# A change to a kernel

A Trainium2 kernel in Tile. Each change is traced through the code before it is run; then its result is given, and at the end why.

## The reference

~~~python
import math
import jax, jax.numpy as jnp
from jax import lax
import numpy as np
D_MODEL = 1024
BATCH = 1
SEQ = 1024
DEPTH = 2
N_A_LAYERS = DEPTH // 2
N_B_LAYERS = DEPTH - N_A_LAYERS
RET_HEADS = 4
RET_QK_DIM = D_MODEL // RET_HEADS
RET_V_DIM = 2 * RET_QK_DIM
RET_CHUNK = 128
DIFF_HEAD_DIM = 64
DIFF_HEADS = D_MODEL // (2 * DIFF_HEAD_DIM)
Q_BLOCK = 128
D_FF = ((8 * D_MODEL // 3 + 127) // 128) * 128
CONV_WIDTH = 3
ROPE_BASE = 10000.0
EPS = 1e-6
kernel_name = "yoco_retention_diffattn_convffn"
def rms_norm(x, g=None):
    xf = x.astype(jnp.float32)
    y = xf * lax.rsqrt(jnp.mean(xf * xf, axis=-1, keepdims=True) + EPS)
    if g is not None:
        y = y * g.astype(jnp.float32)
    return y.astype(x.dtype)
def rotary(x, pos):
    half = x.shape[-1] // 2
    inv = 1.0 / (ROPE_BASE ** jnp.linspace(0.0, 1.0, half, dtype=jnp.float32))
    ang = pos.astype(jnp.float32)[:, None] * inv[None, :]
    cos = jnp.cos(ang)[None, :, None, :]
    sin = jnp.sin(ang)[None, :, None, :]
    xf = x.astype(jnp.float32)
    x1, x2 = xf[..., :half], xf[..., half:]
    return jnp.concatenate([x1 * cos - x2 * sin, x1 * sin + x2 * cos], axis=-1).astype(x.dtype)
def retention(xn, w_in, w_out):
    B, S, _ = xn.shape
    H, dk, dv, C = RET_HEADS, RET_QK_DIM, RET_V_DIM, RET_CHUNK
    dt = xn.dtype
    proj = xn @ w_in
    q, k, v, g = jnp.split(proj, [H * dk, 2 * H * dk, 2 * H * dk + H * dv], axis=-1)
    pos = jnp.arange(S)
    q = rotary(q.reshape(B, S, H, dk), pos)
    k = rotary(k.reshape(B, S, H, dk), pos) * (dk ** -0.5)
    v = v.reshape(B, S, H, dv)
    log_gamma = jnp.log1p(-jnp.power(2.0, -5.0 - jnp.arange(H, dtype=jnp.float32)))
    idx = jnp.arange(C, dtype=jnp.float32)
    rel = idx[:, None] - idx[None, :]
    decay_mask = jnp.where(rel[None] >= 0,
                           jnp.exp(log_gamma[:, None, None] * jnp.maximum(rel, 0.0)[None]),
                           0.0).astype(dt)
    q_decay = jnp.exp(log_gamma[None, :] * (idx[:, None] + 1.0)).astype(dt)
    k_decay = jnp.exp(log_gamma[None, :] * (C - 1.0 - idx[:, None])).astype(dt)
    chunk_decay = jnp.exp(log_gamma * C).astype(dt)
    n = S // C
    def to_chunks(t):
        return jnp.moveaxis(t.reshape(B, n, C, H, t.shape[-1]), 1, 0)
    def step(state, qkv):
        qc, kc, vc = qkv
        s = jnp.einsum('bihd,bjhd->bhij', qc, kc) * decay_mask[None]
        inner = jnp.einsum('bhij,bjhe->bihe', s, vc)
        cross = jnp.einsum('bihd,bhde->bihe', qc * q_decay[None, :, :, None], state)
        new_state = (state * chunk_decay[None, :, None, None]
                     + jnp.einsum('bjhd,bjhe->bhde', kc * k_decay[None, :, :, None], vc))
        return new_state, inner + cross
    state0 = jnp.zeros((B, H, dk, dv), dt)
    _, out = lax.scan(step, state0, (to_chunks(q), to_chunks(k), to_chunks(v)))
    out = jnp.moveaxis(out, 0, 1).reshape(B, S, H, dv)
    out = rms_norm(out).reshape(B, S, H * dv)
    return (jax.nn.silu(g) * out) @ w_out
def diff_attention(xn, k_sh, v_sh, w_q, lam_params, subln_g, w_out, lambda_init):
    B, S, _ = xn.shape
    H, d = DIFF_HEADS, DIFF_HEAD_DIM
    q = (xn @ w_q).reshape(B, S, H, 2, d) * (d ** -0.5)
    nb = S // Q_BLOCK
    q_blocks = jnp.moveaxis(q.reshape(B, nb, Q_BLOCK, H, 2, d), 1, 0)
    lp = lam_params.astype(jnp.float32)
    lam = jnp.exp(jnp.sum(lp[0] * lp[1])) - jnp.exp(jnp.sum(lp[2] * lp[3])) + lambda_init
    kpos = jnp.arange(S)
    def block(args):
        i, qb = args
        qpos = i * Q_BLOCK + jnp.arange(Q_BLOCK)
        s = jnp.einsum('bqhcd,bkhcd->bhcqk', qb, k_sh).astype(jnp.float32)
        s = jnp.where(kpos[None, :] <= qpos[:, None], s, -jnp.inf)
        p = jax.nn.softmax(s, axis=-1)
        a = p[:, :, 0] - lam * p[:, :, 1]
        return jnp.einsum('bhqk,bkhe->bqhe', a.astype(v_sh.dtype), v_sh)
    o = lax.map(block, (jnp.arange(nb), q_blocks))
    o = jnp.moveaxis(o, 0, 1).reshape(B, S, H, 2 * d)
    o = rms_norm(o, subln_g) * (1.0 - lambda_init)
    return o.reshape(B, S, H * 2 * d) @ w_out
def conv_ffn(xn, w_up, conv_w, conv_b, w_down):
    S = xn.shape[1]
    h = xn @ w_up
    hp = jnp.pad(h, ((0, 0), (CONV_WIDTH - 1, 0), (0, 0)))
    hc = conv_b
    for j in range(CONV_WIDTH):
        hc = hc + hp[:, j:j + S] * conv_w[j]
    g, u = jnp.split(hc, 2, axis=-1)
    return (jax.nn.silu(g) * u) @ w_down
def setup_inputs(seed: int = 0) -> dict:
    key = jax.random.key(seed)
    ks = jax.random.split(key, 24)
    D, F = D_MODEL, D_FF
    ret_in = 2 * RET_HEADS * RET_QK_DIM + 2 * RET_HEADS * RET_V_DIM
    ret_v = RET_HEADS * RET_V_DIM
    diff_w = DIFF_HEADS * 2 * DIFF_HEAD_DIM
    def w(k, shape, fan_in):
        return jax.random.normal(k, shape, jnp.float32) * (fan_in ** -0.5)
    def gain(k, shape):
        return 1.0 + 0.02 * jax.random.normal(k, shape, jnp.float32)
    return {
        "x": jax.random.normal(ks[0], (BATCH, SEQ, D), jnp.float32),
        "a_norm_pre": gain(ks[1], (N_A_LAYERS, D)),
        "a_norm_post": gain(ks[2], (N_A_LAYERS, D)),
        "a_w_in": w(ks[3], (N_A_LAYERS, D, ret_in), D),
        "a_w_out": w(ks[4], (N_A_LAYERS, ret_v, D), ret_v),
        "kv_norm": gain(ks[5], (D,)),
        "w_kv": w(ks[6], (D, 2 * diff_w), D),
        "b_norm_pre": gain(ks[7], (N_B_LAYERS, D)),
        "b_norm_post": gain(ks[8], (N_B_LAYERS, D)),
        "b_w_q": w(ks[9], (N_B_LAYERS, D, diff_w), D),
        "b_lambda": 0.1 * jax.random.normal(ks[10], (N_B_LAYERS, 4, DIFF_HEAD_DIM), jnp.float32),
        "b_subln": gain(ks[11], (N_B_LAYERS, 2 * DIFF_HEAD_DIM)),
        "b_w_out": w(ks[12], (N_B_LAYERS, diff_w, D), diff_w),
        "ffn_norm_pre": gain(ks[13], (DEPTH, D)),
        "ffn_norm_post": gain(ks[14], (DEPTH, D)),
        "ffn_w_up": w(ks[15], (DEPTH, D, 2 * F), D),
        "ffn_conv_w": w(ks[16], (DEPTH, CONV_WIDTH, 2 * F), CONV_WIDTH),
        "ffn_conv_b": 0.02 * jax.random.normal(ks[17], (DEPTH, 2 * F), jnp.float32),
        "ffn_w_down": w(ks[18], (DEPTH, F, D), F),
    }
def reference(x, a_norm_pre, a_norm_post, a_w_in, a_w_out, kv_norm, w_kv,
              b_norm_pre, b_norm_post, b_w_q, b_lambda, b_subln, b_w_out,
              ffn_norm_pre, ffn_norm_post, ffn_w_up, ffn_conv_w, ffn_conv_b, ffn_w_down):
    B, S, _ = x.shape
    H, d = DIFF_HEADS, DIFF_HEAD_DIM
    k_sh = None
    v_sh = None
    for layer in range(DEPTH):
        if layer < N_A_LAYERS:
            i = layer
            h = retention(rms_norm(x, a_norm_pre[i]), a_w_in[i], a_w_out[i])
            x = x + rms_norm(h, a_norm_post[i])
        else:
            i = layer - N_A_LAYERS
            if i == 0:
                kv = rms_norm(x, kv_norm) @ w_kv
                k_flat, v_flat = jnp.split(kv, 2, axis=-1)
                k_sh = k_flat.reshape(B, S, H, 2, d)
                v_sh = v_flat.reshape(B, S, H, 2 * d)
            lambda_init = 0.8 - 0.6 * math.exp(-0.3 * layer)
            h = diff_attention(rms_norm(x, b_norm_pre[i]), k_sh, v_sh, b_w_q[i],
                               b_lambda[i], b_subln[i], b_w_out[i], lambda_init)
            x = x + rms_norm(h, b_norm_post[i])
        h = conv_ffn(rms_norm(x, ffn_norm_pre[layer]), ffn_w_up[layer],
                     ffn_conv_w[layer], ffn_conv_b[layer], ffn_w_down[layer])
        x = x + rms_norm(h, ffn_norm_post[layer])
    return x
_drawn_inputs = setup_inputs
def setup_inputs(seed=0):
    import zlib
    import numpy as np
    out = dict(_drawn_inputs(seed))
    spreads = {}
    factors = {'kv_norm': 3.107,
     'b_norm_pre': 4.824,
     'b_norm_post': 17.367,
     'b_subln': 13.553,
     'ffn_norm_post': 3.043}
    for name, (base, spread) in spreads.items():
        noise = np.random.default_rng([zlib.crc32(name.encode()), seed]).standard_normal(out[name].shape)
        drawn = base * np.exp(spread * noise) if base else spread * noise
        out[name] = __import__('jax').numpy.asarray(drawn.astype(out[name].dtype))
    for name, factor in factors.items():
        out[name] = (out[name] * factor).astype(out[name].dtype)
    return out
~~~

## The kernel

This version passes the check below. Parts that the changes do not touch are left out, as marked.

~~~python
import math
from contextlib import ExitStack
from functools import partial
import numpy as np
import concourse.bass as bass
import concourse.tile as tile
from concourse import mybir
from concourse.masks import make_identity
from concourse._compat import with_exitstack
F32 = mybir.dt.float32
F32R = mybir.dt.float32r
BF16 = mybir.dt.bfloat16
AF = mybir.ActivationFunctionType
ALU = mybir.AluOpType
AX = mybir.AxisListType
PSUM = bass.MemoryType.PSUM
DRAM = bass.MemoryType.DRAM
P = 128
S = 1024
D = 1024
NK = D // P
NS = S // P
RH = 4
DK = 256
DV = 512
CH = 512
NJ = CH // P
DH = 8
FF = 2816
NF = FF // P
NE = RH * DV // P
EPS = 1e-6
LAMBDA_INIT = 0.8 - 0.6 * math.exp(-0.3 * 1)
NEG = -1.0e30
N_BESIDE = 4
ORDERED = {mybir.EngineType.Pool, mybir.EngineType.Activation, mybir.EngineType.DVE}
def group_sizes(n):
    rest = n - 3
    return [1] * (rest % 2) + [2] * (rest // 2) + [3]
@with_exitstack
def trunk(ctx: ExitStack, tc: tile.TileContext, A, out, dbg=None):
    nc = tc.nc
    const = ctx.enter_context(tc.tile_pool(name="const", bufs=1))
    dram = ctx.enter_context(tc.tile_pool(name="dram", bufs=1, space=DRAM))
    rawp = ctx.enter_context(tc.tile_pool(name="rawp", bufs=2))
    small = ctx.enter_context(tc.tile_pool(name="small", bufs=4))
    xta = ExitStack()
    xtp = xta.enter_context(tc.tile_pool(name="xta", bufs=1))
    ident = const.tile([P, P], F32, name="ident")
    make_identity(nc, ident)
    mhalf = const.tile([P, 1], F32, name="mhalf")
    nc.vector.memset(mhalf, -0.5)
    gains4 = const.tile([P, 4, NK], F32, name="gains4")
# ... lines 54 to 58 left out
    def open_junk(pool, n):
        junk[0] = pool.tile([P, n], BF16, name="junk")
    def new_xt(pool):
        xh = [pool.tile([P, NK, 512], F32R, name=f"xh{c}", tag=f"xh{c}") for c in range(2)]
        xl = [pool.tile([P, NK, 512], F32R, name=f"xl{c}", tag=f"xl{c}") for c in range(2)]
        return xh, xl
    def load_raw(src):
        raw = rawp.tile([P, 1024], F32, name="raw")
        nc.sync.dma_start(out=raw, in_=src)
        return raw
    def split_to(hi, lo, src):
        nc.scalar.activation(out=hi, in_=src, func=AF.Copy)
        nc.vector.tensor_tensor(out=lo, in0=src, in1=hi.bitcast(F32), op=ALU.subtract)
    def load_w(pool, src, gain=None):
        raw = load_raw(src)
        if gain is not None:
            n = 1024 // gain.shape[1]
            v = raw.rearrange("p (k n) -> p k n", n=n)
            nc.gpsimd.tensor_tensor(out=v, in0=v, in1=gain.unsqueeze(2).broadcast_to([P, gain.shape[1], n]),
                                    op=ALU.mult)
        hl = pool.tile([P, 2, 1024], F32R, name="hl", tag="hl")
        split_to(hl[:, 0, :], hl[:, 1, :], raw)
        return hl
    def mm3(out, sh, sl, mh, ml, start, stop):
        nc.tensor.matmul(out, sh, mh, start=start, stop=False)
        nc.tensor.matmul(out, sh, ml, start=False, stop=False)
        nc.tensor.matmul(out, sl, mh, start=False, stop=stop)
    def rstd(ss, eps):
        r = small.tile([P, 1], F32, name="rstd")
        nc.gpsimd.tensor_scalar(out=r, in0=ss, scalar1=1.0, scalar2=eps, op0=ALU.mult, op1=ALU.add)
        nc.gpsimd.tensor_tensor(out=r, in0=r, in1=mhalf, op=ALU.pow)
        return r
    def mean_square(src, n, to=None):
        ss = small.tile([P, 1], F32, name="ss")
        nc.scalar.activation(out=junk[0][:, :src.shape[1]] if to is None else to, in_=src, func=AF.Square, scale=1.0 / math.sqrt(n), accum_out=ss)
        return ss
    def load_gain(pool, name, src):
        g = pool.tile([P, D], F32, name=name, tag=name)
        nc.sync.dma_start(out=g, in_=src.partition_broadcast(P))
        return g
    def transposed(psp, xn):
        ps = psp.tile([P, NK, P], F32, name="ps")
        for k in range(NK):
            nc.tensor.transpose(ps[:, k, :], xn[:, k * P:(k + 1) * P], ident)
        return ps
    def into_xt(ps, sb, xt):
        xh, xl = xt
        c, b = divmod(sb, 4)
        cols = slice(b * P, (b + 1) * P)
        split_to(xh[c][:, :, cols], xl[c][:, :, cols], ps)
    def finish(mm, add, pool, psp, gpost, x_old, x_new, xt, order=tuple(range(NS))):
        live = {}
        def load(sb):
            live["old", sb] = pool.tile([P, D], F32, name="xold", tag="w4")
            nc.sync.dma_start(out=live["old", sb], in_=x_old[sb])
        def at(t):
            return order[t] if 0 <= t < NS else None
        def power(key, sb):
            live[key, sb] = rstd(live.pop((key, sb)), EPS)
        def scale(sb):
            hs, t = live.pop(("hs", sb))
            nc.vector.scalar_tensor_tensor(out=t, in0=hs, scalar=live.pop(("r", sb)), in1=gpost,
                                           op0=ALU.mult, op1=ALU.mult)
            live["t", sb] = t
        def residual(sb, eng):
            t = live["t", sb]
            eng.tensor_tensor(out=t, in0=t, in1=live.pop(("old", sb)), op=ALU.add)
            if xt is None:
                nc.sync.dma_start(out=x_new[sb], in_=t)
        load(order[0])
        turned = None
        for t in range(NS + 3):
            if at(t + 1) is not None:
                load(at(t + 1))
            a, c = at(t - 1), at(t - 2) if xt is not None else None
            with tc.manual_schedule(engines=ORDERED):
                if turned is not None:
                    into_xt(*turned, xt)
                    turned = None
                if a is not None:
                    live["hs", a] = add(a, None)
                    live["r", a] = mean_square(live["hs", a][0], D)
                if c is not None:
                    live["q", c] = mean_square(live["t", c], D)
                    nc.scalar.dma_start(out=x_new[c], in_=live["t", c])
                if a is not None:
                    power("r", a)
                if c is not None:
                    power("q", c)
                if a is not None:
                    scale(a)
                if c is not None:
                    xh = live["xh", c] = pool.tile([P, D], F32, name="xhn", tag="w4")
                    nc.scalar.activation(out=xh, in_=live.pop(("t", c)), func=AF.Copy, scale=live.pop(("q", c)))
                if a is not None:
                    residual(a, nc.vector if t in (NS, NS - 1) and xt is None or t == NS else nc.gpsimd)
            if xt is None and t == NS - 1:
                break
            if t < NS:
# ... lines 158 to 160 left out
            d = at(t - 3)
            if xt is not None and d is not None:
                turned = transposed(psp, live.pop(("xh", d))), d
        if turned is not None:
            into_xt(*turned, xt)
        if xt is None:
# ... lines 167 to 171 left out
            r = small.tile([P, 1], F32, name="rstd")
# ... lines 173 to 182 left out
    def scratch(name):
        return [dram.tile([P, D], F32, name=f"{name}{sb}") for sb in range(NS)]
    def proj_t(ps, w, xt, halves=(0, 1)):
        xh, xl = xt
        for c in halves:
            for k in range(NK):
                ws = slice(k * P, (k + 1) * P)
                mm3(ps[:, c * 512:(c + 1) * 512], w[:, 0, ws], w[:, 1, ws], xh[c][:, k, :], xl[c][:, k, :],
                    k == 0, k == NK - 1)
    def proj_v(ps, wpair, xt, sb):
        xh, xl = xt
        c, b = divmod(sb, 4)
        xs = slice(b * P, (b + 1) * P)
        for k in range(NK):
            w = wpair[k // 4]
            ws = slice((k % 4) * 256, (k % 4 + 1) * 256)
            mm3(ps, xh[c][:, k, xs], xl[c][:, k, xs], w[:, 0, ws], w[:, 1, ws], k == 0, k == NK - 1)
# ... lines 200 to 202 left out
    o_ret = [dram.tile([4, P, NS, P], F32, name=f"oret{h}") for h in range(RH)]
    o_dif = scratch("odif")
    ps_pool = ExitStack()
    psp = ps_pool.enter_context(tc.tile_pool(name="ps", bufs=4, space=PSUM, reuse_waits="tile"))
    xt = new_xt(xtp)
    with ExitStack() as p1:
        hlp = p1.enter_context(tc.tile_pool(name="hlp1", bufs=3, reuse_waits="tile"))
        vpool = p1.enter_context(tc.tile_pool(name="vpool", bufs=1, reuse_waits="tile"))
        def v_tiles():
            return [[vpool.tile([P, NJ, DV], F32R, name=f"v{n}{c}") for c in range(2)] for n in "hl"]
        def v_weights(h, half):
            return [load_w(hlp, A["w_v"][2 * h + half, kh]) for kh in range(2)]
        def v_split(v, half, c, ps):
            cols = slice(half * 256, (half + 1) * 256)
            split_to(v[0][c][:, :, cols], v[1][c][:, :, cols], ps)
        def project_v(h, v, half):
            w = v_weights(h, half)
            for c in range(2):
                ps = psp.tile([P, NJ, 256], F32, name="ps")
                for j in range(NJ):
                    proj_v(ps[:, j, :], w, xt, c * NJ + j)
                v_split(v, half, c, ps)
        v0 = v_tiles()
        with tc.tile_pool(name="p0", bufs=3, side="right") as p0:
            open_junk(p0, D)
            xs = {}
            def load_x(sb):
                xs[sb] = p0.tile([P, D], F32, name="xn")
                nc.sync.dma_start(out=xs[sb], in_=x_in[sb])
            def first_norm(sb):
                xh = p0.tile([P, D], F32, name="xhn", bufs=2)
                xn = xs.pop(sb)
                r = rstd(mean_square(xn, D), EPS)
                nc.vector.scalar_tensor_tensor(out=xh, in0=xn, scalar=r, in1=gpre, op0=ALU.mult, op1=ALU.mult)
                into_xt(transposed(psp, xh), sb, xt)
# ... lines 238 to 243 left out
            for sb in range(NS):
# ... lines 245 to 249 left out
                if j == 0:
                    ps = psp.tile([P, NJ, 256], F32, name="ps")
# ... lines 252 to 254 left out
        tmp = p1.enter_context(tc.tile_pool(name="tmp1", bufs=5, reuse_waits="tile"))
        qkp = p1.enter_context(tc.tile_pool(name="qkp", bufs=1, reuse_waits="tile"))
        cos = qkp.tile([P, S], F32, name="cos")
        sin = qkp.tile([P, S], F32, name="sin")
        def rope(off, ps):
            hi = qkp.tile([P, 2, S], F32R, name=f"qk{off}h")
            lo = qkp.tile([P, 2, S], F32R, name=f"qk{off}l")
            for c in range(2):
                cs = slice(c * 512, (c + 1) * 512)
                for d, (f0, f1, op) in enumerate(((cos, sin, ALU.subtract), (sin, cos, ALU.add))):
                    a = tmp.tile([P, 512], F32, name="t2", tag="t2")
                    b = tmp.tile([P, 512], F32, name="t2", tag="t2")
# ... lines 267 to 271 left out
        def project_qk(h, off):
            ps = []
            for d in range(2):
                w = load_w(hlp, A["w_t"][off + 2 * h + d])
                if h == 0 and off == 0 and d == 1:
                    load_tables()
                ps.append(psp.tile([P, S], F32, name="ps"))
                proj_t(ps[d], w, xt)
            return rope(off, ps)
        rt = p1.enter_context(tc.tile_pool(name="rt", bufs=1, reuse_waits="tile"))
        tri = rt.tile([P, CH], BF16, name="tri")
        tabs = rt.tile([P, 3, NJ, RH], F32, name="tabs")
        identr = rt.tile([P, P], F32R, name="identr")
        def load_tables():
            nc.sync.dma_start(out=cos, in_=A["cos"])
            nc.sync.dma_start(out=sin, in_=A["sin"])
            traw = tmp.tile([P, CH], F32, name="t2", tag="t2")
            nc.sync.dma_start(out=traw, in_=A["tri"])
            nc.vector.tensor_copy(out=tri, in_=traw)
            nc.sync.dma_start(out=tabs, in_=A["tabs"])
            nc.vector.tensor_copy(out=identr, in_=ident)
        def scores(h, q, k, c):
            spots = ((0, 0, 0), (0, 512, 1), (1, 0, 2), (0, 896, 3))
            ps = [psp.tile([P, 1024], F32, name="ps") for _ in range(2)]
# ... lines 296 to 303 left out
            for t, o, j in spots:
                n = CH - j * P
                pt = rt.tile([P, 2, n], F32R, name=f"pt{j}")
                a = tmp.tile([P, 512], F32, name="t2", tag="t2")
# ... lines 308 to 313 left out
        def k_natural(h, k):
            kn = []
            for d in range(2):
                ps = psp.tile([P, NJ, P], F32, name="ps")
# ... lines 318 to 321 left out
                t = rt.tile([P, 2, NJ, P], F32R, name=f"kn{d}")
                for j in range(NJ):
                    sc = tabs[:, 1, j, h:h + 1]
                    nc.scalar.activation(out=t[:, 0, j, :], in_=ps[:, j, :], func=AF.Copy, scale=sc)
                    nc.vector.scalar_tensor_tensor(out=t[:, 1, j, :], in0=ps[:, j, :], scalar=sc,
                                                   in1=t[:, 0, j, :].bitcast(F32),
# ... lines 328 to 330 left out
        def make_state(kn, vh, vl):
            st = rt.tile([P, 2, 2, DV], F32R, name="state")
            ps = psp.tile([P, 2, DV], F32, name="ps")
            for d in range(2):
                for j in range(NJ):
                    mm3(ps[:, d, :], kn[d][:, 0, j, :], kn[d][:, 1, j, :], vh[0][:, j, :], vl[0][:, j, :],
                        j == 0, j == NJ - 1)
            split_to(st[:, 0], st[:, 1], ps)
            return st
        def outputs(h, c, pt, vh, vl, q, st):
            for pair in range(2):
                ps = psp.tile([P, 2, DV], F32, name="ps")
                for u in range(2):
                    i = 2 * pair + u
                    for j in range(i + 1):
                        isl = slice((i - j) * P, (i - j + 1) * P)
                        mm3(ps[:, u, :], pt[j][:, 0, isl], pt[j][:, 1, isl], vh[c][:, j, :], vl[c][:, j, :],
                            j == 0, st is None and j == i)
                    if st is not None:
                        qs = slice(c * CH + i * P, c * CH + (i + 1) * P)
                        for d in range(2):
                            mm3(ps[:, u, :], q[0][:, d, qs], q[1][:, d, qs], st[:, 0, d, :], st[:, 1, d, :],
                                False, d == 1)
                for u in range(2):
                    i = 2 * pair + u
                    o = tmp.tile([P, DV], F32, name="t2", tag="t2")
                    r = rstd(mean_square(ps[:, u, :], DV, o), tabs[:, 2, i, h:h + 1])
                    nc.scalar.activation(out=o, in_=ps[:, u, :], func=AF.Copy, scale=r)
                    nc.scalar.dma_start(out=o_ret[h][:, :, c * NJ + i, :].rearrange("e p n -> p e n"),
                                      in_=o.rearrange("p (e n) -> p e n", n=P))
# ... lines 361 to 372 left out
    def gated(wk, up, n_blk, w_down, fin):
        acc = [None] * NS
        def products(ps, acts, ws, sb, fs, whole=True):
            ss = slice(sb * P, (sb + 1) * P)
            for halves in ((0, 1),) if whole else ((0,), (1,)):
                for f in fs:
                    ah, al = acts[f][:, 0, ss], acts[f][:, 1, ss]
                    for a, m, n in ((ah, 0, 0), (ah, 1, 1), (al, 0, 2)):
                        for half in halves:
                            hs = slice(half * 512, (half + 1) * 512)
                            nc.tensor.matmul(ps[:, half, :], a, ws[f][:, m, hs], start=f == 0 and n == 0,
                                             stop=f == len(ws) - 1 and n == 2)
        def new_ps():
            return psp.tile([P, 2, 512], F32, name="ps")
        def flat(ps):
            return ps.rearrange("p a b -> p (a b)")
        def down(first, acts, ids):
            ws = [load_w(wk.hlp, w_down[i]) for i in ids]
            for sb in range(NS):
                ps = new_ps()
                products(ps, acts, ws, sb, range(len(ws)))
                if first:
                    acc[sb] = wk.accp.tile([P, D], F32, name="acc")
                    nc.vector.tensor_copy(out=acc[sb], in_=flat(ps))
                else:
                    nc.vector.tensor_tensor(out=acc[sb], in0=flat(ps), in1=acc[sb], op=ALU.add)
# ... lines 399 to 401 left out
        for gi, g in enumerate(sizes):
# ... lines 403 to 405 left out
            for u, i in enumerate(ids):
                acts.append(up(i))
                if u == 0 and todo is not None:
                    down(*todo)
            todo = (gi == 0, acts, ids)
# ... lines 411 to 413 left out
        EARLY = 2
# ... lines 415 to 431 left out
        def add(sb, half):
            ps, a = flat(sums[sb]), acc[sb]
            if half is not None:
                hs = slice(half * 512, (half + 1) * 512)
                ps, a = ps[:, hs], a[:, hs]
            nc.vector.tensor_tensor(out=a, in0=ps, in1=a, op=ALU.add)
            return a, a
# ... lines 439 to 441 left out
    def open_mid(wk, tag, side):
        st = wk.mid = ExitStack()
        wk.accp = st.enter_context(tc.tile_pool(name="acc" + tag, bufs=8, side=side, reuse_waits="tile"))
        wk.w4 = st.enter_context(tc.tile_pool(name="w4" + tag, bufs=6, side=side, reuse_waits="tile"))
        wk.gp = st.enter_context(tc.tile_pool(name="gp" + tag, bufs=1, side=side, reuse_waits="tile"))
        open_junk(wk.gp, D)
    def open_ops(wk, tag):
        st = wk.ops = ExitStack()
        wk.hlp = st.enter_context(tc.tile_pool(name="hlp" + tag, bufs=5, reuse_waits="tile"))
        wk.actp = st.enter_context(tc.tile_pool(name="act" + tag, bufs=3, reuse_waits="tile"))
    def ret_up(wk, xt):
        def up(e):
            w = load_w(wk.hlp, A["w_t"][16 + e])
            on = wk.w4.tile([P, NS, P], F32, name="on", tag="w4")
            nc.sync.dma_start(out=on, in_=o_ret[e // 4][e % 4])
            ps = psp.tile([P, S], F32, name="ps")
            proj_t(ps, w, xt)
            pso = psp.tile([P, S], F32, name="ps")
            for sb in range(NS):
                nc.tensor.transpose(pso[:, sb * P:(sb + 1) * P], on[:, sb, :], ident)
            sg = wk.w4.tile([P, S], F32, name="sg", tag="w4")
            nc.scalar.activation(out=sg, in_=ps, func=AF.Silu)
            nc.vector.tensor_tensor(out=sg, in0=pso, in1=sg, op=ALU.mult)
            act = wk.actp.tile([P, 2, S], F32R, name="act")
# ... lines 466 to 468 left out
    def ffn_up(wk, layer, xt, tail, w_pool=None, on_drained=None):
        cw = []
        gpre = gains4[:, 2 + layer, :]
        def conv(n, ps, hc, c0, c1):
            if not cw:
                cw.append(wk.gp.tile([P, 2 * NF, 4], F32, name="cw"))
                nc.sync.dma_start(out=cw[0], in_=A["conv"][layer])
            nc.scalar.activation(out=hc[:, c0:c1], in_=ps[:, c0:c1], func=AF.Identity, scale=cw[0][:, n, 2:3],
                                 bias=cw[0][:, n, 3:4])
            for j in (1, 2):
                b = max(c0, j)
                nc.vector.scalar_tensor_tensor(out=hc[:, b:c1], in0=ps[:, b - j:c1 - j],
                                               scalar=cw[0][:, n, 2 - j:3 - j],
                                               in1=hc[:, b:c1], op0=ALU.mult, op1=ALU.add)
        def gate(hg, hu, act, c0, c1, eng):
            cs = slice(c0, c1)
            nc.scalar.activation(out=hg[:, cs], in_=hg[:, cs], func=AF.Silu)
            eng.tensor_tensor(out=hg[:, cs], in0=hg[:, cs], in1=hu[:, cs], op=ALU.mult)
            split_to(act[:, 0, cs], act[:, 1, cs], hg[:, cs])
        def tiles():
            return [wk.w4.tile([P, S], F32, name="hc", tag="w4") for _ in range(2)]
        def up(f):
# ... lines 491 to 494 left out
            if f == 0:
                ws = [load_w(w_pool or wk.hlp, A["w_up"][layer, n], gpre) for n in ns]
                for w in ws:
                    next(tail)
                    pss.append(psp.tile([P, S], F32, name="ps"))
# ... lines 500 to 502 left out
                for ps, w in zip(pss, ws):
                    proj_t(ps, w, xt, (1,))
                if on_drained is not None:
                    on_drained()
            hc = tiles()
            for u, n in enumerate(ns):
                if f > 0:
                    w = load_w(wk.hlp, A["w_up"][layer, n], gpre)
                    pss.append(psp.tile([P, S], F32, name="ps"))
                    proj_t(pss[u], w, xt)
                conv(n, pss[u], hc[u], 0, S)
            act = wk.actp.tile([P, 2, S], F32R, name="act")
            gate(*hc, act, 0, S, nc.gpsimd)
            return act
        def up_last(ns):
            ws = [load_w(wk.hlp, A["w_up"][layer, n], gpre) for n in ns]
            hc = tiles()
            pss = [psp.tile([P, S], F32, name="ps") for _ in ns]
# ... lines 521 to 523 left out
            act = wk.actp.tile([P, 2, S], F32R, name="act")
            gate(*hc, act, 0, 512, nc.vector)
            def rest():
                for u, n in enumerate(ns):
                    proj_t(pss[u], ws[u], xt, (1,))
                    conv(n, pss[u], hc[u], 512, S)
                    if u == 1:
                        gate(*hc, act, 512, S, nc.vector)
                    yield
            return act, rest()
        return up
    def rows(w, n):
        return [w[i * P:(i + 1) * P, :] for i in range(n)]
# ... lines 537 to 545 left out
    def last(mm, add):
        xt3.append(new_xt(xtp))
        g = load_gain(wk.gp, "gpost", A["ffn_norm_post"][0])
        return finish(mm, add, wk.w4, psp, g, x1, x2, xt3[0])
    tail = gated(wk, ffn_up(wk, 0, xt, tail), NF, rows(A["w_down"][0], NF), last)
    xt = xt3[0]
    HALF = (slice(0, 64), slice(64, 128))
# ... lines 553 to 555 left out
    def qk_tiles(name):
        return [qkp.tile([P, S], F32R, name=f"{name}{c}") for c in range(2)]
    def spread_q(dst, cols, ps):
        qs, ql = dst
        for c in range(2):
            me, ot = HALF[c], HALF[1 - c]
            split_to(qs[c][me, cols], ql[me, cols], ps[me])
            nc.scalar.dma_start(out=qs[c][ot, cols].bitcast(F32), in_=qs[c][me, cols].bitcast(F32))
    def spread_k(ks, cols, ps):
        kl = qkp.tile([P, 512], F32R, name="kl", bufs=1)
        for c in range(2):
            me, ot = HALF[c], HALF[1 - c]
            split_to(ks[c][me, cols], kl[me], ps[me])
            nc.sync.dma_start(out=ks[c][ot, cols].bitcast(F32), in_=kl[me].bitcast(F32))
    def proj_half(ps, w, c):
        xh, xl = xt
        for k in range(NK):
            ws = slice(k * P, (k + 1) * P)
            mm3(ps, w[:, 0, ws], w[:, 1, ws], xh[c][:, k, :], xl[c][:, k, :], k == 0, k == NK - 1)
    COLS = (slice(0, 512), slice(512, 1024))
    wkq = [load_w(wk.hlp, A["w_kv_k"][0], gkv), load_w(wk.hlp, A["w_q"][0], gq)]
    pkq = []
    for w in wkq:
        next(tail)
        pkq.append(psp.tile([P, S], F32, name="ps"))
# ... lines 581 to 584 left out
    qkp = qk4.enter_context(tc.tile_pool(name="qk4", bufs=2, side="right", reuse_waits="tile"))
    hlp = hl4.enter_context(tc.tile_pool(name="hlp4", bufs=3, side="right", reuse_waits="tile"))
    def load_v(p):
        gv = gkv.rearrange("p (a k) -> p a k", a=2)
        return [load_w(hlp, A["w_kv_v"][p, kh], gv[:, kh, :]) for kh in range(2)]
    wv = load_v(0)
    ks = qk_tiles("ks")
    qs = qk_tiles("qs"), qkp.tile([P, S], F32R, name="ql")
    for ps, w, spread, dst in ((pkq[0], wkq[0], spread_k, ks), (pkq[1], wkq[1], spread_q, qs)):
# ... lines 594 to 599 left out
    pj = p4.enter_context(tc.tile_pool(name="pj", bufs=2, space=PSUM, reuse_waits="tile"))
    pss = p4.enter_context(tc.tile_pool(name="pss", bufs=2, space=PSUM, reuse_waits="tile"))
    pst = p4.enter_context(tc.tile_pool(name="pst", bufs=2, space=PSUM, reuse_waits="tile"))
    vp = p4.enter_context(tc.tile_pool(name="vp", bufs=2, reuse_waits="tile"))
    sp = p4.enter_context(tc.tile_pool(name="sp", bufs=4, reuse_waits="tile"))
    at = p4.enter_context(tc.tile_pool(name="at", bufs=2, reuse_waits="tile"))
    ct = p4.enter_context(tc.tile_pool(name="ct", bufs=1, reuse_waits="tile"))
    open_junk(ct, P)
    mask = ct.tile([P, S], BF16, name="mask")
    mraw = load_raw(A["mask"])
    nc.vector.tensor_copy(out=mask, in_=mraw)
    lam = ct.tile([P, 2], F32, name="lam")
    lp = rawp.tile([P, 1024], F32, name="raw")
    nc.sync.dma_start(out=lp[:, 0:256].rearrange("p (a d) -> p a d", a=4), in_=A["b_lambda"].partition_broadcast(P))
    for u in range(2):
        b0 = u * 128
        nc.vector.tensor_tensor(out=lp[:, 256 + u * 64:320 + u * 64], in0=lp[:, b0:b0 + 64],
                                in1=lp[:, b0 + 64:b0 + 128], op=ALU.mult)
    nc.vector.tensor_reduce(out=lam, in_=lp[:, 256:384].rearrange("p (a d) -> p a d", a=2), axis=AX.X, op=ALU.add)
    nc.scalar.activation(out=lam, in_=lam, func=AF.Exp)
    nc.vector.tensor_tensor(out=lam[:, 0:1], in0=lam[:, 0:1], in1=lam[:, 1:2], op=ALU.subtract)
    nc.vector.tensor_scalar(out=lam[:, 0:1], in0=lam[:, 0:1], scalar1=1.0, scalar2=LAMBDA_INIT,
                            op0=ALU.mult, op1=ALU.add)
    def v_tiles():
        return [vp.tile([P, NS, 256], F32R, name=f"v{u}") for u in "hl"]
    def v_chunk(v, w, sb):
        ps = pj.tile([P, 2, 256], F32, name="pj")
        for u in range(2):
            proj_v(ps[:, u, :], w, xt, sb + u)
        split_to(v[0][:, sb:sb + 2, :], v[1][:, sb:sb + 2, :], ps)
    def head_units(h):
        units = []
        hold = {}
        xh, xl = xt
        for name, src, gain in (("k", A["w_kv_k"], gkv), ("q", A["w_q"], gq)):
            def load(name=name, src=src, gain=gain):
                hold[name] = load_w(hlp, src[h], gain)
            for c in range(2):
                for part in range(2):
                    def run(name=name, c=c, part=part):
                        if part == 0:
                            if c == 0:
                                res = heads.setdefault(h, {})
                                res[name] = (qk_tiles("ks") if name == "k" else
                                             (qk_tiles("qs"), qkp.tile([P, S], F32R, name="ql")))
                            hold["ps"] = pj.tile([P, 512], F32, name="pj")
                        w = hold[name]
                        for k in range(4 * part, 4 * part + 4):
                            ws = slice(k * P, (k + 1) * P)
                            mm3(hold["ps"], w[:, 0, ws], w[:, 1, ws], xh[c][:, k, :], xl[c][:, k, :],
                                k == 0, k == NK - 1)
                        if part == 1:
                            (spread_k if name == "k" else spread_q)(heads[h][name], COLS[c], hold["ps"])
                    units.append((load if c == 0 and part == 0 else None, run))
        p, first = (h // 2, True) if h % 2 == 0 else ((h - 1) // 2, False)
        def load_vw():
            hold["v"] = load_v(p)
        for sb in range(4):
            def run(sb=sb):
                if first and sb == 0:
                    vs[p] = v_tiles()
                if sb % 2 == 0:
                    hold["ps"] = pj.tile([P, 2, 256], F32, name="pj")
                at = sb if first else 4 + sb
                proj_v(hold["ps"][:, sb % 2, :], hold["v"], xt, at)
                if sb % 2 == 1:
                    split_to(vs[p][0][:, at - 1:at + 1, :], vs[p][1][:, at - 1:at + 1, :], hold["ps"])
            units.append((load_vw if sb == 0 else None, run))
        return units
    def softmax_block(i, q, k):
        w = (i + 1) * P
        cols = slice(i * P, (i + 1) * P)
        l = small.tile([P, 2], F32, name="l")
        ss = []
        for c in range(2):
            ps = pss.tile([P, S], F32, name="pss")
            for n0 in range(0, w, 512):
                ns = slice(n0, min(n0 + 512, w))
                nc.tensor.matmul(ps[:, ns], q[0][c][:, cols], k[c][:, ns], start=True, stop=False)
                nc.tensor.matmul(ps[:, ns], q[1][HALF[c], cols], k[c][HALF[c], ns], start=False, stop=True)
            s = sp.tile([P, S], F32, name="s")
            m = small.tile([P, 1], F32, name="m")
            nc.vector.tensor_tensor_reduce(out=s[:, :w], in0=ps[:, :w], in1=mask[:, S - w:], scale=1.0,
                                           scalar=-3.0e38, op0=ALU.add, op1=ALU.max, accum_out=m)
            nc.gpsimd.tensor_scalar(out=m, in0=m, scalar1=-0.125, scalar2=0.0, op0=ALU.mult, op1=ALU.add)
            nc.scalar.activation(out=s[:, :w], in_=s[:, :w], func=AF.Exp, scale=0.125, bias=m,
                                 accum_out=l[:, c:c + 1])
            ss.append(s)
        rl = small.tile([P, 2], F32, name="rl")
        nc.vector.reciprocal(out=rl, in_=l)
        nc.vector.tensor_scalar(out=ss[1][:, :w], in0=ss[1][:, :w], scalar1=rl[:, 1:2], scalar2=lam[:, 0:1],
                                op0=ALU.mult, op1=ALU.mult)
        nc.vector.scalar_tensor_tensor(out=ss[0][:, :w], in0=ss[0][:, :w], scalar=rl[:, 0:1], in1=ss[1][:, :w],
                                       op0=ALU.mult, op1=ALU.subtract)
        return ss[0]
    def transpose_a(i, a, dst):
        us = slice((i % 2) * P, (i % 2 + 1) * P)
        for b0 in range(0, i + 1, 4):
            n = min(4, i + 1 - b0)
            ps = pst.tile([P, 4, P], F32, name="pst")
            for b in range(n):
                nc.tensor.transpose(ps[:, b, :], a[:, (b0 + b) * P:(b0 + b + 1) * P], ident)
            ah, al = dst[b0 // 4]
            split_to(ah[:, :n, us], al[:, :n, us], ps[:, :n, :])
    def attend(h, p, dst, v):
        hs = slice((h % 2) * P, (h % 2 + 1) * P)
        ps = pst.tile([P, 512], F32, name="pst")
        last = 2 * p + 1
        for b in range(last + 1):
            ah, al = dst[b // 4]
            cs = slice(P if b == last else 0, 256)
            mm3(ps[:, cs], v[0][:, b, hs], v[1][:, b, hs], ah[:, b % 4, cs], al[:, b % 4, cs],
                b == 0, b == last)
        ot = at.tile([P, 256], F32, name="ot", bufs=1)
        nc.vector.tensor_copy(out=ot, in_=ps[:, :256])
        return ot
    def head_out(h, p, ot):
        po = pst.tile([P, 2, P], F32, name="pst")
        for u in range(2):
            nc.tensor.transpose(po[:, u, :], ot[:, u * P:(u + 1) * P], ident)
        on = at.tile([P, 2, P], F32, name="on", bufs=1)
        for u in range(2):
            r = rstd(mean_square(po[:, u, :], P), EPS)
            nc.scalar.activation(out=on[:, u, :], in_=po[:, u, :], func=AF.Copy, scale=r)
            nc.scalar.dma_start(out=o_dif[2 * p + u][:, h * P:(h + 1) * P], in_=on[:, u, :])
    vs = {0: v_tiles()}
    for sb in range(0, NS // 2, 2):
        v_chunk(vs[0], wv, sb)
    wo = {}
    def load_wo(e):
        if e == 0:
            wo["t"] = [[xtp.tile([P, 4, D], F32R, name=f"wo{n}{u}", tag=f"x{n}{u}") for u in range(2)] for n in "hl"]
            wo["sub"] = ct.tile([P, 1], F32, name="sub")
            nc.sync.dma_start(out=wo["sub"], in_=A["b_subln"])
            nc.vector.tensor_scalar(out=wo["sub"], in0=wo["sub"], scalar1=1.0 - LAMBDA_INIT, scalar2=None,
                                    op0=ALU.mult)
        raw = load_raw(A["b_w_out"][e * P:(e + 1) * P, :])
        nc.gpsimd.tensor_scalar(out=raw, in0=raw, scalar1=wo["sub"], scalar2=0.0, op0=ALU.mult, op1=ALU.add)
        split_to(wo["t"][0][e // 4][:, e % 4, :], wo["t"][1][e // 4][:, e % 4, :], raw)
    h_dif = [dram.tile([P, D], F32, name=f"hdif{sb}") for sb in range(N_BESIDE)]
    bes = {}
    def beside_load(sb):
        bes["on"] = ob.tile([P, D], F32, name="on")
        nc.sync.dma_start(out=bes["on"], in_=o_dif[sb])
    def beside_turn(sb):
        ot = bes["ot", sb] = ob.tile([P, 2, DH, P], F32R, name="ot", bufs=2)
        for u in range(2):
            es = slice(4 * u, 4 * u + 4)
            ps = pst.tile([P, 4, P], F32, name="pst")
            for e in range(4):
                nc.tensor.transpose(ps[:, e, :], bes["on"][:, (4 * u + e) * P:(4 * u + e + 1) * P], ident)
            split_to(ot[:, 0, es], ot[:, 1, es], ps)
    def beside_mm(sb):
        ot = bes.pop(("ot", sb))
        hs = ob.tile([P, D], F32, name="hs")
        for half in range(2):
            cols = COLS[half]
            ps = pj.tile([P, 512], F32, name="pj")
            for e in range(DH):
                mm3(ps, ot[:, 0, e, :], ot[:, 1, e, :], wo["t"][0][e // 4][:, e % 4, cols],
                    wo["t"][1][e // 4][:, e % 4, cols], e == 0, e == DH - 1)
            nc.scalar.activation(out=hs[:, cols], in_=ps, func=AF.Copy)
        nc.scalar.dma_start(out=h_dif[sb], in_=hs)
    heads = {0: {"q": qs, "k": ks}}
    UNITS = (1, 1, 1, 1, 2, 2, 2, 2)
    AHEAD = 3
    LAST_FILL = {0: ((load_wo, 0), (load_wo, 1)), 1: ((load_wo, 2), (load_wo, 3)),
                 2: ((load_wo, 4), (load_wo, 5)), 3: ((load_wo, 6), (load_wo, 7)),
                 4: ((beside_load, 0),), 5: ((beside_turn, 0), (beside_load, 1)),
                 6: ((beside_mm, 0), (beside_turn, 1), (beside_load, 2)), 7: ((beside_mm, 1), (beside_turn, 2), (beside_load, 3))}
    units = [u for h in range(1, DH) for u in head_units(h)]
    loaded = ran = 0
    def next_unit():
        nonlocal loaded, ran
        while loaded < min(len(units), ran + 1 + AHEAD):
            if units[loaded][0] is not None:
                units[loaded][0]()
            loaded += 1
        units[ran][1]()
        ran += 1
    prev = done = pv = None
    order = tc.manual_schedule(engines={mybir.EngineType.PE})
    order.__enter__()
    for h in range(DH):
        q, k = heads[h]["q"], heads[h]["k"]
        if h == DH - 1:
            hl4.close()
            ob = hl4.enter_context(tc.tile_pool(name="ob", bufs=1, side="right", reuse_waits="tile"))
        for i in range(NS):
            if i % 2 == 0:
                dst = [(at.tile([P, 4, 256], F32R, name="ath"), at.tile([P, 4, 256], F32R, name="atl"))
                       for _ in range((i + 1) // 4 + 1)]
            a = softmax_block(i, q, k)
            if pv is not None:
                head_out(*pv)
                pv = None
            work = []
            if h < DH - 1:
                for _ in range(UNITS[i]):
                    work.append(next_unit)
            else:
                work = [partial(fn, arg) for fn, arg in LAST_FILL[i]]
            for u in range(max(1, len(work))):
                if u < len(work):
                    work[u]()
                if u == 0 and done is not None:
                    pv = done[:2] + (attend(*done),)
                    done = None
            if prev is not None:
                ph, pi, pa, pd = prev
                transpose_a(pi, pa, pd)
                if pi % 2 == 1:
                    done = (ph, pi // 2, pd, vs[ph // 2])
            prev = (h, i, a, dst)
    ph, pi, pa, pd = prev
    transpose_a(pi, pa, pd)
    if pv is not None:
        head_out(*pv)
    beside_mm(2)
    beside_turn(3)
    ot = attend(ph, pi // 2, pd, vs[ph // 2])
    beside_mm(3)
    head_out(ph, pi // 2, ot)
    order.__exit__(None, None, None)
    p4.close()
    hl4.close()
    qk4.close()
    psp = ps_pool.enter_context(tc.tile_pool(name="ps", bufs=4, space=PSUM, reuse_waits="tile"))
    xtb = ctx.enter_context(tc.tile_pool(name="xtb", bufs=1, side="right", reuse_waits="tile"))
    p5 = ExitStack()
    w5 = p5.enter_context(tc.tile_pool(name="w5", bufs=5, side="right", reuse_waits="tile"))
    t5 = p5.enter_context(tc.tile_pool(name="t5", bufs=2, side="right", reuse_waits="tile"))
    g5 = p5.enter_context(tc.tile_pool(name="g5", bufs=1, side="right", reuse_waits="tile"))
    o5s = ExitStack()
    o5 = o5s.enter_context(tc.tile_pool(name="o5", bufs=3, reuse_waits="tile"))
    open_junk(g5, D)
    gpost = load_gain(g5, "gpost", A["b_norm_post"])
    xt = new_xt(xtb)
    heads_t = {}
    sums = {}
    def load_o(sb):
        on = o5.tile([P, D], F32, name="on", bufs=2)
        nc.sync.dma_start(out=on, in_=o_dif[sb])
        ot = o5.tile([P, 2, D], F32R, name="ot", tag="hl")
        split_to(ot[:, 0], ot[:, 1], transposed(psp, on).rearrange("p a b -> p (a b)"))
        heads_t[sb] = ot
    def mm(sb):
        if sb < N_BESIDE:
            sums[sb] = t5.tile([P, D], F32, name="t")
            nc.sync.dma_start(out=sums[sb], in_=h_dif[sb])
            return
        if sb == N_BESIDE:
            load_o(sb)
        ot = heads_t.pop(sb)
        ps = psp.tile([P, 2, 512], F32, name="ps")
        for half in range(2):
            hs = slice(half * 512, (half + 1) * 512)
            for e in range(DH):
                wh, wl = wo["t"][0][e // 4][:, e % 4, hs], wo["t"][1][e // 4][:, e % 4, hs]
                es = slice(e * P, (e + 1) * P)
                mm3(ps[:, half, :], ot[:, 0, es], ot[:, 1, es], wh, wl, e == 0, e == DH - 1)
            if half == 0 and sb + 1 < NS:
                load_o(sb + 1)
        sums[sb] = ps.rearrange("p a b -> p (a b)")
    def add(sb, half):
        hs = sums.pop(sb)
        return hs, hs if sb < N_BESIDE else t5.tile([P, D], F32, name="t")
    tail = finish(mm, add, w5, psp, gpost, x2, x3, xt, (0, 1, 4, 2, 3, 5, 6, 7))
    wk = Work()
    def drained():
        o5s.close()
        xta.close()
        p5.close()
        open_ops(wk, "b")
        open_mid(wk, "b", "right")
    def last(mm, add):
        g = load_gain(wk.gp, "gpost", A["ffn_norm_post"][1])
        return finish(mm, add, wk.w4, psp, g, x3, x_out, None)
    tail = gated(wk, ffn_up(wk, 1, xt, tail, o5, drained), NF, rows(A["w_down"][1], NF), last)
    for _ in tail:
        pass
    wk.mid.close()
    wk.ops.close()
    ps_pool.close()
def layout(inputs):
    a = {k: np.asarray(v) for k, v in inputs.items()}
    f32 = np.float32
    c = np.ascontiguousarray
    def col_blocks(w):
        n = w.shape[1] // P
        return c(w.reshape(NK, P, n, P).transpose(2, 1, 0, 3).reshape(n, P, NK * P))
    def v_blocks(w):
        n = w.shape[1] // 256
        return c(w.reshape(2, 4, P, n, 256).transpose(3, 0, 2, 1, 4).reshape(n, 2, P, 1024))
    w_in = a["a_w_in"][0]
    w_kv = a["w_kv"]
    r = {
        "x": c(a["x"][0]),
        "a_norm_pre": c(a["a_norm_pre"][0]),
        "a_norm_post": c(a["a_norm_post"][0]),
        "w_t": col_blocks(np.concatenate([w_in[:, :2048], w_in[:, 4096:]], axis=1)),
        "w_v": v_blocks(w_in[:, 2048:4096]),
        "a_w_out": c(a["a_w_out"][0]),
        "kv_norm": c(a["kv_norm"].reshape(NK, P).T),
        "b_norm_pre": c(a["b_norm_pre"].reshape(NK, P).T),
        "w_kv_k": col_blocks(w_kv[:, :1024]),
        "w_kv_v": v_blocks(w_kv[:, 1024:]),
        "w_q": col_blocks(a["b_w_q"][0]),
        "b_norm_post": c(a["b_norm_post"][0]),
        "b_lambda": c(a["b_lambda"][0]),
        "b_subln": c(a["b_subln"].reshape(P, 1)),
        "b_w_out": c(a["b_w_out"][0]),
        "ffn_norm_pre": c(a["ffn_norm_pre"].reshape(2, NK, P).transpose(0, 2, 1)),
        "ffn_norm_post": c(a["ffn_norm_post"]),
        "w_up": np.stack([col_blocks(w) for w in a["ffn_w_up"]]),
        "w_down": c(a["ffn_w_down"]),
        "conv": c(np.concatenate([a["ffn_conv_w"], a["ffn_conv_b"][:, None]], axis=1)
                  .reshape(2, 4, 2 * NF, P).transpose(0, 3, 2, 1)),
    }
    inv = (f32(1.0) / np.power(f32(10000.0), np.linspace(0.0, 1.0, P, dtype=f32))).astype(f32)
    ang = (np.arange(S, dtype=f32)[None, :] * inv[:, None]).astype(f32)
    r["cos"] = np.cos(ang.astype(np.float64)).astype(f32)
    r["sin"] = np.sin(ang.astype(np.float64)).astype(f32)
    r["tri"] = (np.arange(CH)[None, :] >= np.arange(P)[:, None]).astype(f32)
# ... lines 924 to 932 left out
def kernel(**inputs):
    import concourse.bacc as bacc
    from concourse.bass_utils import run_bass_kernel_spmd
    nc = bacc.Bacc("TRN2", target_bir_lowering=False, num_devices=1)
    arrays = {f"in_{k}": v for k, v in layout(inputs).items()}
    A = {k[3:]: nc.dram_tensor(k, v.shape, mybir.dt.from_np(v.dtype), kind="ExternalInput").ap()
         for k, v in arrays.items()}
    out = nc.dram_tensor("out", (1, S, D), F32, kind="ExternalOutput").ap()
    with tile.TileContext(nc) as tc:
        trunk(tc, A, out)
    r = run_bass_kernel_spmd(nc, [arrays], core_ids=[0])
    return r.results[0]["out"]
~~~

## The check

Each version is built for the chip and then run in the instruction-level simulator with its race detector on. The run must end, and the outputs must be finite and agree with the reference within bounds. A version can fail by a data race, a semaphore race, a deadlock, NaN or inf, wrong values, a read of memory that it has not written, or a refusal by the build. The simulator fills memory that was never written with NaN and refuses most reads of bytes that still belong to an earlier tile. Tile gives a tile its slot at its first write; tiles of one tag take their slots in the order in which the code first writes them, while other ready work may be reordered; a deadlock over slots is found when the kernel is built.

## Change 1, to the kernel above

~~~diff
--- before.py
+++ after.py
@@ -711,7 +711,7 @@
             mm3(ps[:, cs], v[0][:, b, hs], v[1][:, b, hs], ah[:, b % 4, cs], al[:, b % 4, cs],
                 b == 0, b == last)
         ot = at.tile([P, 256], F32, name="ot", bufs=1)
-        nc.vector.tensor_copy(out=ot, in_=ps[:, :256])
+        nc.scalar.activation(out=ot, in_=ps[:, :256], func=AF.Copy)
         return ot
     def head_out(h, p, ot):
         po = pst.tile([P, 2, P], F32, name="pst")
@@ -765,8 +765,8 @@
     AHEAD = 3
     LAST_FILL = {0: ((load_wo, 0), (load_wo, 1)), 1: ((load_wo, 2), (load_wo, 3)),
                  2: ((load_wo, 4), (load_wo, 5)), 3: ((load_wo, 6), (load_wo, 7)),
-                 4: ((beside_load, 0),), 5: ((beside_turn, 0), (beside_load, 1)),
-                 6: ((beside_mm, 0), (beside_turn, 1), (beside_load, 2)), 7: ((beside_mm, 1), (beside_turn, 2), (beside_load, 3))}
+                 4: (), 5: ((beside_load, 0),), 6: ((beside_turn, 0), (beside_load, 1)),
+                 7: ((beside_mm, 0), (beside_turn, 1), (beside_load, 2))}
     units = [u for h in range(1, DH) for u in head_units(h)]
     loaded = ran = 0
     def next_unit():
@@ -790,9 +790,6 @@
                 dst = [(at.tile([P, 4, 256], F32R, name="ath"), at.tile([P, 4, 256], F32R, name="atl"))
                        for _ in range((i + 1) // 4 + 1)]
             a = softmax_block(i, q, k)
-            if pv is not None:
-                head_out(*pv)
-                pv = None
             work = []
             if h < DH - 1:
                 for _ in range(UNITS[i]):
@@ -802,6 +799,9 @@
             for u in range(max(1, len(work))):
                 if u < len(work):
                     work[u]()
+                if u == 0 and pv is not None:
+                    head_out(*pv)
+                    pv = None
                 if u == 0 and done is not None:
                     pv = done[:2] + (attend(*done),)
                     done = None
@@ -815,6 +815,9 @@
     transpose_a(pi, pa, pd)
     if pv is not None:
         head_out(*pv)
+    beside_mm(1)
+    beside_turn(2)
+    beside_load(3)
     beside_mm(2)
     beside_turn(3)
     ot = attend(ph, pi // 2, pd, vs[ph // 2])
~~~

### Trace

1. The diff, hunk by hunk.
 - `attend`: the copy of `ps[:, :256]` (one `pst` bank) into `ot` (`at` pool, bufs=1, [128,256] F32) moves from VectorE to ScalarE.
 - `LAST_FILL`: entries 4 to 7 shift the `beside_*` calls one or more blocks later; entry 4 becomes empty. Buffers: `ob` tags `on`(1), `ot`(2), `hs`(1), DRAM `o_dif`, `h_dif`, PSUM `pst`, `pj`.
 - Loop, two hunks: `head_out(*pv)` moves from before the work to after `work[0]` and before `attend`.
 - Tail: `beside_mm(1)`, `beside_turn(2)`, `beside_load(3)` are added before `beside_mm(2)`.

2. The ScalarE copy. Is the operand legal? The Trainium skill's page "PSUM — Partial Sum Buffer" lets ScalarE read PSUM, and the output is fp32 in SBUF. Both extents are [128,256]. Is every column written? In `attend`, `last = 2*p+1` is at least 1, so b=0 is never `last` and writes columns 0:256 with start. The final b adds only to 128:256. All 256 columns hold data before the copy. `AF.Copy` without scale keeps the value, so numerics are not a concern.

3. The WAR on that `ot`. One slot is shared by successive attends. Its readers are the PE transposes in `head_out`, `nc.tensor.transpose(po[:, u, :], ot[:, u * P:(u + 1) * P], ident)`. The removed VectorE copy carried a wait on the matmuls and a wait on those transposes. The new instruction names the same two tiles, so Tile derives both waits for the ScalarE queue. On that queue the Square and Copy of `head_out` touch `po`, `junk` and `on`, not `ot`.

4. Could `head_out` now come after the next `attend` in the manual PE order, with the single `ot` slot still held? The new lines put `if u == 0 and pv is not None: head_out(*pv); pv = None` directly above the `done` branch. The order at u=0 is work[0], head_out, attend. The old transposes precede the new copy's matmuls on PE, so the slot frees.

5. Does u=0 always run? `range(max(1, len(work)))` gives one trip when `LAST_FILL[4]` is `()`. There `u < len(work)` is 0 < 0, false, so no index is taken and `head_out` still runs.

6. Hand run of the pipeline for h=7.
 - i=0: pv=(6,2) from the last block of h=6; load_wo 0, head_out(6,2), load_wo 1, transpose (6,7), done=(6,3).
 - i=1: attend(6,3), transpose (7,0).
 - i=2: head_out(6,3), transpose (7,1), done=(7,0).
 - i=3: attend(7,0), transpose (7,2).
 - i=4: head_out(7,0), transpose (7,3), done=(7,1).
 - i=5: beside_load(0), attend(7,1), transpose (7,4).
 - i=6: beside_turn(0), head_out(7,1), beside_load(1), transpose (7,5), done=(7,2).
 - i=7: beside_mm(0), attend(7,2), beside_turn(1), beside_load(2), transpose (7,6).
 - tail: transpose (7,7), head_out(7,2), mm(1), turn(2), load(3), mm(2), turn(3), attend(7,3), mm(3), head_out(7,3).

7. Is any `o_dif[sb]` read traced before head 7 has written it? `head_out(h, p)` writes `o_dif[2 * p + u]`. Blocks 0 and 1 come from head_out(7,0) at i=4; load(0) is at i=5 and load(1) at i=6. Blocks 2 and 3 come from head_out(7,1) at i=6; load(2) is at i=7 and load(3) in the tail. Had `beside_load(0)` stayed at i=4 as work[0], it would have preceded the moved `head_out`; the shifted table avoids exactly this. The tiles are pool tiles in DRAM, so each load has a RAW on the ScalarE-issued writes. The skill's "DMA: Bandwidth & Descriptors" says shared engines give no write-to-read order, only the completion semaphore; Tile's tracked dependence supplies that wait.

8. The single `bes["on"]`. Sequence: load0, turn0, load1, turn1, load2, turn2, load3, turn3. Every load follows the turn that reads its predecessor, and the dictionary entry at each turn is the matching block. The slot wait of load(3) is on turn(2)'s transposes, already ahead of it in PE order. No cycle forms here.

9. `ot` in `ob`, bufs=2. turn0 at i=6, then mm0 and turn1 at i=7, mm1, turn2, mm2, turn3, mm3. At most one is live between pairs, and each `bes.pop(("ot", sb))` finds its key once. Nothing is popped twice: mm(0) is in the loop only, and mm(1), mm(2), mm(3) in the tail only. `h_dif[0..3]` are all written, as `mm(sb)` for `sb < N_BESIDE` later needs.

10. `hs`, bufs=1: mm(1)'s first ScalarE copy waits for the DMA of `hs` from mm(0). That DMA depends only on mm(0)'s two copies, whose matmuls are earlier on PE. Likewise for mm(2) after mm(1). This is delay at most. `pj` has two one-bank slots, and each mm takes one per half, released by its copy. All head units have finished: 7 heads x 12 units = 84, and `UNITS` sums to 12 over h=0..6, again 84, so no held `pj` tile remains.

11. `pst`, two slots. Could moving the order leave three tiles needed at once? At i=6 the order is turn0 (two tiles), head_out's `po`, transpose_a(5) (two tiles). At i=7 it is attend, turn1 (two), transpose_a(6) (two). Each tile is filled by PE and drained by ScalarE or VectorE before the third is filled; no drain needs a later PE instruction. For attend(7,2), the new copy needs the `ot` slot, whose last readers are head_out(7,1)'s transposes at i=6, earlier. In the tail, attend(7,3) follows head_out(7,2). Closed by code order.

12. `ath`/`atl`, bufs=2: pair p+1 is first written by transpose_a at the end of the block in which attend(p) ran. For p=2 both slots are needed at i=5, after attend(7,1) at u=0 of i=5. Pair 3 begins at i=7 after attend(7,2). The attend positions have not moved.

13. For h<7 the moved `head_out` follows the first `next_unit()`. That unit may leave `hold["ps"]` open in `pj`, but `head_out` takes `pst`, so an unfinished accumulation is not in its bank. `small` slots `ss` and `rstd` are consumed within `head_out`. `at`'s `on` waits for its earlier DMA, two blocks older.

14. `wo["t"]` and space. All eight `load_wo` calls lie in i=0..3; mm(0) now runs at i=7, later than all of them. `ob` still opens after `hl4.close()` at h=7 with unchanged tile sizes: 4 + 16 + 4 = 24 KiB. No pool grows. The omitted lines of `finish` and `ffn_up` are not touched by these hunks.

15. Weighing. The riskiest new access is `beside_load` against head 7's moved writes of `o_dif`; it is closed by head_out(7,0) at i=4 before load(0) at i=5, and head_out(7,1) at i=6 before load(2) at i=7. The next is the one-slot `ot` written from ScalarE, closed by the head_out-before-attend order at u=0. No fault was found, so the version is expected to pass with the same values.

Verdict before the run: it passes the check (chance of passing: 93 in 100).

### Result

The version passed the check.

## Why change 1 passed

A near version produced NaN or inf:

~~~text
NonfiniteError: odif0_109 has 16384 nan elements, 12.5%
~~~

From that version to this one:

~~~diff
--- before.py
+++ after.py
@@ -766,6 +766,6 @@
     LAST_FILL = {0: ((load_wo, 0), (load_wo, 1)), 1: ((load_wo, 2), (load_wo, 3)),
                  2: ((load_wo, 4), (load_wo, 5)), 3: ((load_wo, 6), (load_wo, 7)),
-                 4: ((beside_load, 0),), 5: ((beside_turn, 0), (beside_load, 1)),
-                 6: ((beside_mm, 0), (beside_turn, 1), (beside_load, 2)), 7: ((beside_mm, 1), (beside_turn, 2), (beside_load, 3))}
+                 4: (), 5: ((beside_load, 0),), 6: ((beside_turn, 0), (beside_load, 1)),
+                 7: ((beside_mm, 0), (beside_turn, 1), (beside_load, 2))}
     units = [u for h in range(1, DH) for u in head_units(h)]
     loaded = ran = 0
@@ -816,4 +816,7 @@
     if pv is not None:
         head_out(*pv)
+    beside_mm(1)
+    beside_turn(2)
+    beside_load(3)
     beside_mm(2)
     beside_turn(3)
~~~

The riskiest place is `beside_load(0)`, which reads all of `o_dif[0]`, including the columns `head_out(7, 0)` stores. In the passing kernel before the change, `head_out(*pv)` stood at the top of the block, so `(beside_load, 0)` at i=4 came after it.

The change puts `head_out(*pv)` after `work[u]()` at u=0. Here `5: ((beside_load, 0),)` keeps the read one block later than head_out(7,0), which runs at i=4 with `4: ()`.

The near version kept `4: ((beside_load, 0),)`. The load was then traced as work[0], before head 7's store. The message fits: each head owns 128 of 1024 columns, and 128 × 128 = 16384 elements, 12.5% of 131072. The name `odif0` gives the tile. The message names no instruction pair, but load(0) is the only early one: in that table load(1) falls at i=5, load(2) at i=6 after the moved call, and load(3) at i=7.

The order of the two calls comes from the code, the rule from how Tile tracks a tile's accesses, and the message agrees: Tile orders a read after the writes traced before it, so a read traced first has no write to wait for.

On a chip. No chip run of this version is shown, and a pass in the simulator leaves that open.

The trace in hindsight. The forecast was right. Step 7 decided it: it ran head_out(7,0) at i=4 against load(0) at i=5, and named the unshifted table as the version that would break, which the near run bears out. Recounts agree: 12 units a head, 84 in all; 24 KiB in `ob`; two `dst` pairs from i=4 on. The pass also settles, for the build and the simulator, the single `ot` slot of steps 3 and 4, the `pst` order of step 11 and the `ath`/`atl` slots of step 12. Step 14 rightly set the left-out lines aside, and no verdict rested on them.

To carry over. When a call that stores to a DRAM tile is moved later within a software-pipelined loop, list every load of that tile with its block and its place inside the block, and check that each is still traced after the last store it needs.
